# A change to a kernel

A Trainium2 kernel in raw Bass. Each change is traced through the code before it is run; then its result is given, and at the end why.

## The inputs

From the reference program:

~~~python
D_MODEL = 1024
BATCH = 1
SEQ = 256
DEPTH = 2
DEC_BATCH = 8
DEC_SEQ = 8
PAST_LEN = 2048
PAGE_SIZE = 128
A_HEADS = 4
A_DK = 128
A_DV = 128
CONV_W = 4
A_CONV_DIM = A_HEADS * (2 * A_DK + A_DV)
A_GATE = A_HEADS * A_DV
B_HEADS = 4
B_DK = 128
B_DV = 128
B_QK = B_HEADS * B_DK
B_VD = B_HEADS * B_DV
ROPE_BASE = 10000.0
CHUNK = 64
C_HD = 64
C_HEADS = D_MODEL // C_HD
C_DECAY_LORA = 64
C_AAA_LORA = 64
C_GATE_LORA = 128
RWKV_GN_EPS = 64e-5
MEM_LEN = 256
X_HEADS = 4
X_HD = D_MODEL // X_HEADS
X_DIM = X_HEADS * X_HD
N_GROUPS = 4
EXP_PER_GROUP = 8
TOP_K_IN_GROUP = 2
EXP_FF = 256
N_AB = (DEPTH + 1) // 2
N_C = DEPTH // 2
AB_IN = A_CONV_DIM + 2 * A_HEADS + A_GATE + 2 * B_QK + 2 * B_VD
AB_MIX = A_HEADS * A_DV + B_HEADS * B_DV
DEEPNORM_ALPHA = (2.0 * DEPTH) ** 0.25
DEEPNORM_BETA = (8.0 * DEPTH) ** -0.25
LN_EPS = 1e-5
RMS_EPS = 1e-6
kernel_name = 'hybrid_deltanet_retention_rwkv7_hmoe_step'
F32 = jnp.float32
~~~

The reference program's inputs, by name, type and shape:

~~~text
x_prompt: float32 [1, 256, 1024]
x_sample: float32 [8, 8, 1024]
mem_prompt: float32 [1, 256, 1024]
cache_mem_k: float32 [2, 8, 256, 4, 256]
cache_mem_v: float32 [2, 8, 256, 4, 256]
state_conv_a: float32 [1, 8, 3, 1536]
state_delta: float32 [1, 8, 4, 128, 128]
state_ret: float32 [1, 8, 4, 128, 128]
state_shift_c: float32 [1, 8, 1024]
state_wkv: float32 [1, 8, 16, 64, 64]
ab_w_in: float32 [1, 1024, 4104]
ab_conv_w: float32 [1, 4, 1536]
ab_a_log: float32 [1, 4]
ab_dt_bias: float32 [1, 4]
ab_norm_w: float32 [1, 128]
ab_w_out: float32 [1, 1024, 1024]
c_mu: float32 [1, 6, 1024]
c_w_r: float32 [1, 1024, 1024]
c_w_k: float32 [1, 1024, 1024]
c_w_v: float32 [1, 1024, 1024]
c_w0: float32 [1, 1024]
c_w_w1: float32 [1, 1024, 64]
c_w_w2: float32 [1, 64, 1024]
c_a0: float32 [1, 1024]
c_w_a1: float32 [1, 1024, 64]
c_w_a2: float32 [1, 64, 1024]
c_w_g1: float32 [1, 1024, 128]
c_w_g2: float32 [1, 128, 1024]
c_k_k: float32 [1, 1024]
c_k_a: float32 [1, 1024]
c_r_k: float32 [1, 16, 64]
c_ln_w: float32 [1, 1024]
c_ln_b: float32 [1, 1024]
c_w_out: float32 [1, 1024, 1024]
x_w_q: float32 [2, 1024, 1024]
x_w_k: float32 [2, 1024, 1024]
x_w_v: float32 [2, 1024, 1024]
x_w_o: float32 [2, 1024, 1024]
moe_w_grp: float32 [2, 1024, 4]
moe_b_grp: float32 [2, 4]
moe_w_exp: float32 [2, 4, 1024, 8]
moe_b_exp: float32 [2, 4, 8]
moe_w1: float32 [2, 4, 8, 1024, 256]
moe_w3: float32 [2, 4, 8, 1024, 256]
moe_w2: float32 [2, 4, 8, 256, 1024]
ln_w: float32 [2, 3, 1024]
ln_b: float32 [2, 3, 1024]
~~~

## The kernel

This version passes the check below. Parts that the changes do not touch are left out, as marked.

~~~python
import contextlib
import numpy as np
import concourse.bass as bass
from concourse import mybir
F32 = mybir.dt.float32
I32 = mybir.dt.int32
ALU = mybir.AluOpType
ACT = mybir.ActivationFunctionType
AX = mybir.AxisListType.X
D = 1024
KT = D // 128
SEQ, SEQS, STEPS = 256, 8, 8
SAMPLE = SEQS * STEPS
TOK = SEQ + SAMPLE
# ... lines 15 to 28 left out
PAST = 2048
def constants():
# ... lines 31 to 40 left out
    for s in (1, 2, 4, 8, 16, 32):
        same = i[:, None] // (2 * s) == i[None, :] // (2 * s)
        parts[f"level{s}"] = same & (i[:, None] // s % 2 == 1) & (i[None, :] // s % 2 == 0)
        parts[f"upper{s}"] = np.tile(parts[f"level{s}"][0:64, 0:64].T, (2, 1))
# ... lines 45 to 47 left out
    parts["ident_chunk"] = np.tile(np.eye(64), (2, 1))
    parts["pair"] = i[:, None] // 64 == i[None, :] // 64
    half = 64
    inv = np.float32(10000.0) ** (-np.linspace(0.0, 1.0, half, dtype=np.float32))
    pos = np.concatenate([np.arange(256), PAST + np.arange(64) % 8, np.zeros(64)]).astype(np.float32)
# ... lines 53 to 69 left out
    at, cols = {}, 0
# ... lines 71 to 73 left out
        at[name] = (cols, a.shape[1])
# ... lines 75 to 80 left out
    def up(self, by=1):
        self.sent += by
        return self.sem, by
    def at(self, n):
        return self.sem, self.base + n
class Kernel:
    def __init__(self, nc, ins, outs, at, stack):
        self.nc, self.ins, self.outs, self.at, self.stack = nc, ins, outs, at, stack
# ... lines 89 to 95 left out
    def phase(self, *names):
        got = [self.sem(n) for n in names]
        for s in got:
            s.base = s.sent
        with self.nc.Block() as block:
            yield (block, *got)
    def sb(self, stack, name, shape, dt=F32):
        self.uid += 1
        return stack.enter_context(self.nc.sbuf_tensor(f"{name}_{self.uid}", shape, dt))
    def const(self, name, rows=128):
        a, n = self.at[name]
        return self.cst[0:rows, a:a + n]
def chain(eng, sig):
    def link(ins):
        ins.then_inc(*sig.up())
        eng.wait_ge(sig.sem, sig.sent)
# ... lines 112 to 116 left out
def weight_chunks(K):
    I = K.ins
    chunks, first = [], {}
# ... lines 120 to 143 left out
    I = K.ins
    up = [(lambda s, j=j: s.rearrange("p (k j f) -> p k j f", k=KT, j=2)[:, :, j, :],
           I[w][layer, g, e].rearrange("(k p) f -> p k f", p=128)) for j, w in enumerate(("moe_w1", "moe_w3"))]
# ... lines 147 to 154 left out
def run_ahead(K, sp, first, full, counts):
    for n, count in enumerate(counts):
        sp.wait_ge(*full.at(count))
# ... lines 158 to 162 left out
def transpose_phase(K, groups):
    nc = K.nc
    with K.phase("tr_full", "tr_act", "tr_dve") as (block, full, by_act, by_dve):
# ... lines 166 to 170 left out
        def _(pe):
            for n, (srcs, dst) in enumerate(groups):
                if n >= 4:
                    pe.wait_ge(*(by_act if n % 2 == 0 else by_dve).at((n - 4) // 2 + 1))
                for j, s in enumerate(srcs):
                    last = nc.tensor.transpose(view(n)[:, j, :], s, K.const("ident")[0:s.shape[0], 0:s.shape[0]])
                last.then_inc(*full.up())
        @block.scalar
        def _(act):
            for n in range(0, len(groups), 2):
                act.wait_ge(*full.at(n + 1))
                nc.scalar.copy(groups[n][1], view(n)).then_inc(*by_act.up())
        @block.vector
        def _(dve):
            for n in range(1, len(groups), 2):
                dve.wait_ge(*full.at(n + 1))
                nc.vector.tensor_copy(groups[n][1], view(n)).then_inc(*by_dve.up())
def token_major_phase(K, first, n_chunks, xT, tiles, dest, stores=(), stored_later=None,
# ... lines 189 to 191 left out
    with K.phase("mm_full", "mm_act", "mm_dve", "stored", "aside_step") as (
# ... lines 193 to 207 left out
            def _(pool):
                aside(pool, scaled)
# ... lines 210 to 223 left out
        def _(act):
            for n in range(0, len(units), 2):
                act.wait_ge(*full.at(n + 1))
                g, t = units[n]
                nc.scalar.copy(dest(g, t), K.ps[n % 4][0:tiles[t][1], :]).then_inc(*by_act.up())
        @block.vector
        def _(dve):
            for n in range(1, len(units), 2):
                dve.wait_ge(*full.at(n + 1))
                g, t = units[n]
                nc.vector.tensor_copy(dest(g, t), K.ps[n % 4][0:tiles[t][1], :]).then_inc(*by_dve.up())
# ... lines 235 to 238 left out
        def _(sp):
            run_ahead(K, sp, first, full, [4 * (g + 1) for g in range(n_chunks)])
# ... lines 241 to 254 left out
        def _(act):
            for f in range(0, 4 * n_chunks, 2):
                act.wait_ge(*full.at(f + 1))
                for dst, src in dest(f, K.ps[f % 4]):
                    last = nc.scalar.copy(dst, src)
                last.then_inc(*by_act.up())
        @block.vector
        def _(dve):
            for f in range(1, 4 * n_chunks, 2):
                dve.wait_ge(*full.at(f + 1))
                for dst, src in dest(f, K.ps[f % 4]):
                    last = nc.vector.tensor_copy(dst, src)
                last.then_inc(*by_dve.up())
# ... lines 268 to 274 left out
def row_broadcast(ap, rows=128):
# ... lines 276 to 280 left out
        last = nc.vector.bn_stats(stats[0:rows, h, :], K.x[0:rows, t, h * 512:(h + 1) * 512])
# ... lines 282 to 297 left out
            def _(sp):
                sp.dma_start(lnw[:, :], row_broadcast(K.ins["ln_w"][layer, which])).then_inc(*rows_in.up(16))
                sp.dma_start(lnb[:, :], row_broadcast(K.ins["ln_b"][layer, which])).then_inc(*rows_in.up(16))
                run_ahead(K, sp, first, full, [TILES, TILES])
# ... lines 302 to 315 left out
            def _(act):
                for t in range(TILES):
                    act.wait_ge(*var.at(t + 1))
                    nc.scalar.activation(mv[0:ROWS[t], t, 2:3], mv[0:ROWS[t], t, 1:2], ACT.Sqrt).then_inc(*std.up())
# ... lines 320 to 353 left out
    nc, I, O = K.nc, K.ins, K.outs
# ... lines 355 to 372 left out
        def _(dve):
            nc.vector.memset(raw[:, :, 0:3], 0.0)
        @block.tensor
        def _(pe):
            pe.wait_ge(*loaded.at(48))
            for t in range(TILES):
                for k in range(KT):
                    last = nc.tensor.matmul(K.ps[4][0:ROWS[t], 8 * t:8 * t + 8], K.xT[:, k, cols_of(t)],
                                            wab[:, k, :], start=(k == 0), stop=(k == KT - 1))
            last.then_inc(*full.up())
# ... lines 383 to 419 left out
        def _(pe):
            for f, (srcs, dst) in enumerate(groups):
                last = nc.tensor.transpose(K.ps[f % 4][:, f // 4 * 24:f // 4 * 24 + 24], srcs[0],
                                           K.const("ident")[0:24, 0:24])
            last.then_inc(*full.up())
        @block.vector
        def _(dve):
            dve.wait_ge(*full.at(1))
            for f, (srcs, dst) in enumerate(groups):
                src = K.ps[f % 4][:, f // 4 * 24:f // 4 * 24 + 24].rearrange("p (a b j) -> p a b j", a=1, b=SEQS)
                nc.vector.tensor_copy(dst, src)
# ... lines 431 to 458 left out
            def _(pool):
                nc.gpsimd.tensor_copy(last3[:, :, 0:3], raw[:, :, SEQ:SEQ + 3])
                nc.gpsimd.tensor_copy(last3[:, :, 3:27].rearrange("p f (b j) -> p f b j", b=SEQS),
                                      samples[:, :, :, STEPS:STEPS + 3])
            @block.scalar
            def _(act):
                for f in range(12):
                    act.wait_ge(*conv.at(f + 1))
                    nc.scalar.activation(place(f), place(f), ACT.Silu)
# ... lines 468 to 476 left out
            def _(sp):
                sp.dma_start(O[4][0, 0], tail[0:3, :]).then_inc(*stored.up(16))
                sp.dma_start(O[9][0].rearrange("b j n -> (b j) n"), tail[3:27, :]).then_inc(*stored.up(16))
                sp.wait_ge(*stored.at(32))
            @block.gpsimd
            def _(pool):
                for n, (i, h) in enumerate(heads):
                    if n >= 2:
                        pool.wait_ge(*summed.at(n - 1))
                    nc.gpsimd.tensor_tensor(sq[:, n % 2, :], kq[:, i, h, :], kq[:, i, h, :], ALU.mult
                                            ).then_inc(*sqd.up())
            @block.tensor
            def _(pe):
                for n in range(8):
                    pe.wait_ge(*sqd.at(n + 1))
                    if n >= 2:
                        pe.wait_ge(*rooted.at(n - 1))
                    nc.tensor.matmul(K.ps[n % 2][:, 0:TOK], K.const("ones"), sq[:, n % 2, :], start=True, stop=True
                                     ).then_inc(*summed.up())
# ... lines 496 to 517 left out
def ab_rotary(K, st, qk, kq):
    nc = K.nc
    with contextlib.ExitStack() as tmp:
        t1 = K.sb(tmp, "t1", [128, 8, 64])
        t2 = K.sb(tmp, "t2", [128, 8, 64])
# ... lines 523 to 544 left out
def invert_phase(K, low, T, R, work, units, levels):
    nc = K.nc
    c, y = work
    with K.phase("inv_cut", "inv_y", "inv_yc", "inv_d", "inv_t", "inv_r") as (block, cut, ys, yc, ds, ts, rs):
        steps = [(s, n) for s in levels for n in range(len(units)) if s in units[n][2]]
        prior = {}
# ... lines 551 to 553 left out
        def _(pool):
            for m, (s, n) in enumerate(steps):
                i, rows, _ = units[n]
                if m >= 2:
                    pool.wait_ge(*ys.at(m - 1))
                mask = K.const(f"level{s}")[0:rows, 0:rows].unsqueeze(1).broadcast_to([rows, 4, rows])
                nc.gpsimd.tensor_tensor(c[0:rows, m % 2, :, 0:rows], low[0:rows, i, :, 0:rows], mask, ALU.mult
                                        ).then_inc(*cut.up())
        @block.tensor
        def _(pe):
            for m, (s, n) in enumerate(steps):
                i, rows, _ = units[n]
                b = m % 2
                pe.wait_ge(*cut.at(m + 1))
                if prior[m] >= 0:
                    pe.wait_ge(*ts.at(prior[m] + 1))
                    pe.wait_ge(*rs.at(prior[m] + 1))
                if m >= 2:
                    pe.wait_ge(*yc.at(m - 1))
# ... lines 573 to 575 left out
                last.then_inc(*ys.up())
                pe.wait_ge(*yc.at(m + 1))
                if m >= 2:
                    pe.wait_ge(*ts.at(m - 1))
                    pe.wait_ge(*rs.at(m - 1))
# ... lines 581 to 586 left out
                last.then_inc(*ds.up())
        @block.scalar
        def _(act):
            for m, (s, n) in enumerate(steps):
                i, rows, _ = units[n]
                act.wait_ge(*ys.at(m + 1))
                if m >= 2:
                    act.wait_ge(*ds.at(m - 1))
                nc.scalar.copy(y[0:rows, m % 2, :, 0:rows],
                               K.ps[m % 2][0:rows, 0:4 * rows].rearrange("p (h n) -> p h n", h=4)).then_inc(*yc.up())
        @block.vector
        def _(dve):
            for m, (s, n) in enumerate(steps):
                i, rows, _ = units[n]
                dve.wait_ge(*ds.at(m + 1))
# ... lines 602 to 605 left out
def first_level(K, low, T, R, units):
    nc = K.nc
    with K.phase("vector_step") as (block, step):
        @block.vector
        def _(dve):
            link = chain(dve, step)
            for i, rows, _ in units:
                d = T[0:rows, i, :, 0:rows]
                mask = K.const("level1")[0:rows, 0:rows].unsqueeze(1).broadcast_to([rows, 4, rows])
# ... lines 615 to 620 left out
def ab_scan(K, st, kq, v, kd, ab, o):
    nc, I, O = K.nc, K.ins, K.outs
    qkd = K.sb(st, "qkd", [128, TILES, 8, 128])
    R = K.sb(st, "R", [128, TILES, 4, 128])
# ... lines 625 to 630 left out
    with contextlib.ExitStack() as tmp:
# ... lines 632 to 639 left out
        T = K.sb(tmp, "T", [128, TILES, 4, 128])
# ... lines 641 to 645 left out
            def _(sp):
                sp.dma_start(arow[:, 0:4], row_broadcast(I["ab_a_log"][0])).then_inc(*loaded.up(16))
                sp.dma_start(arow[:, 4:8], row_broadcast(I["ab_dt_bias"][0])).then_inc(*loaded.up(16))
# ... lines 649 to 790 left out
    nc, I, O = K.nc, K.ins, K.outs
    with contextlib.ExitStack() as tmp:
        S = K.sb(tmp, "S", [128, 8, 128])
# ... lines 794 to 797 left out
def ab_chunk(K, n, kq, v, kd, qkd, R, egc, nbeg, total, o, S, vn, r_):
    nc, I, O = K.nc, K.ins, K.outs
    sample = n == 4
    t, off = (2, 0) if sample else (n // 2, 64 * (n % 2))
    sl = slice(off, off + 64)
    c = slice(AT[t] + off, AT[t] + off + 64)
    with contextlib.ExitStack() as tmp:
        if sample:
            ab_sample_states(K, tmp, kq)
        with K.phase("ks_full", "r_done", "vn_full", "vn_done", "o_full", "o_scaled", "o_done", "su_full",
# ... lines 808 to 810 left out
            def _(pe):
# ... lines 812 to 839 left out
                last.then_inc(*of.up())
# ... lines 841 to 847 left out
            def _(act):
                act.wait_ge(*vf.at(1))
                nc.scalar.copy(vn[sl, :, :], K.ps[3][sl, :].rearrange("p (h n) -> p h n", h=4)).then_inc(*vd.up())
# ... lines 851 to 856 left out
            def _(dve):
# ... lines 858 to 874 left out
                dve.wait_ge(*of.at(1))
# ... lines 876 to 886 left out
                def _(sp):
                    sp.wait_ge(*sd.at(1))
                    for q, i in ((0, 5), (1, 6)):
                        sp.dma_start(O[i][0, 0].rearrange("h k v -> k h v"), S[:, 4 * q:4 * q + 4, :]
                                     ).then_inc(*out.up(16))
                    sp.wait_ge(*out.at(32))
        if sample:
            ab_sample_update(K, tmp, kd, v, vn, total)
def ab_sample_states(K, tmp, kq):
    nc, I = K.nc, K.ins
    K.byst = K.sb(tmp, "byst", [128, 8, 2, SAMPLE])
    K.state = K.sb(tmp, "state", [128, 2, SEQS, 128])
    with K.phase("st_in0", "st_in1", "st_full", "st_done") as (block, in0, in1, full, done):
        ins = (in0, in1)
        @block.sync
        def _(sp):
            for h in range(8):
                if h >= 2:
                    sp.wait_ge(*full.at(h - 1))
                src = I["state_delta" if h < 4 else "state_ret"][0, :, h % 4].rearrange("b k v -> k b v")
                sp.dma_start(K.state[:, h % 2, :, :], src).then_inc(*ins[h % 2].up(16))
        @block.tensor
        def _(pe):
            for h in range(8):
# ... lines 911 to 913 left out
                bank = K.ps[h % 2][:, 0:2 * SAMPLE].rearrange("p (i c) -> p i c", i=2)
# ... lines 915 to 920 left out
        def _(act):
            for h in range(8):
                act.wait_ge(*full.at(h + 1))
                nc.scalar.copy(K.byst[:, h, :, :], K.ps[h % 2][:, 0:2 * SAMPLE].rearrange("p (i c) -> p i c", i=2)
                               ).then_inc(*done.up())
def ab_sample_update(K, tmp, kd, v, vn, total):
    nc, I, O = K.nc, K.ins, K.outs
# ... lines 928 to 979 left out
    nc, I = K.nc, K.ins
# ... lines 981 to 988 left out
            def _(sp):
                for t in range(TILES):
                    sp.dma_start(gate[0:ROWS[t], t, :], K.scratch["gate"][cols_of(t), :]).then_inc(*loaded.up(16))
                sp.dma_start(nw[:, :], row_broadcast(I["ab_norm_w"][0])).then_inc(*loaded.up(16))
# ... lines 993 to 1036 left out
    K.caches_in = [[K.sem(f"{n}_in{i}") for i in range(CACHES)] for n in ("keys", "values")]
# ... lines 1038 to 1056 left out
    nc, I, O = K.nc, K.ins, K.outs
# ... lines 1058 to 1062 left out
            def _(act):
                act.dma_start(mem[:, :, :], I["mem_prompt"][0].rearrange("(t p) n -> p t n", p=128)
                              ).then_inc(*loaded.up(16))
                act.wait_ge(*loaded.at(16))
# ... lines 1067 to 1084 left out
def attend_prompt(K, layer, qT, kT, v, oT, caches, stored):
    nc = K.nc
    with contextlib.ExitStack() as tmp:
# ... lines 1088 to 1093 left out
            def _(sp):
                for b in range(CACHES):
                    for which in range(2):
                        load_cache(K, sp, layer, b, which, caches, K.caches_in[which])
            @block.gpsimd
            def _(pool):
                nc.gpsimd.memset(qT[:, :, TOK:WIDE], 0.0)
# ... lines 1101 to 1121 left out
            def _(act):
                for n in range(8):
                    act.wait_ge(*maxed.at(n + 1))
                    nc.scalar.activation(p[:, n, :], K.ps[n][:, 0:MEM], ACT.Exp,
                                         scale=XSCALE, bias=col[:, 1, n:n + 1], accum_out=col[:, 2, n:n + 1]
                                         ).then_inc(*exped.up())
        transpose_phase(K, [([p[:, 4 * q + j, m * 128:(m + 1) * 128] for j in range(4)],
                             pT[:, m, 4 * q:4 * q + 4, :]) for m in range(2) for q in range(2)])
        with K.phase("mm_full", "mm_act") as (block, full, by_act):
            @block.sync
            def _(sp):
                sp.wait_ge(*stored.at(32))
# ... lines 1134 to 1144 left out
            def _(act):
                for f in range(KT):
                    act.wait_ge(*full.at(f + 1))
                    nc.scalar.copy(oT[:, f, 0:SEQ], K.ps[f % 4][:, 0:SEQ]).then_inc(*by_act.up())
def attend_samples(K, layer, qT, oT, caches):
    nc = K.nc
    kc, vc = caches
    with contextlib.ExitStack() as tmp:
# ... lines 1153 to 1158 left out
        with K.phase("kt_full", "kt_act", "kt_dve", "sc_full", "max_done", "exp_done", "p_done", "pt_full",
# ... lines 1160 to 1165 left out
            def _(sp):
                for b in range(CACHES, SEQS + 2):
# ... lines 1168 to 1170 left out
                    if b - 2 >= CACHES:
                        sp.wait_ge(*of.at(b - 2 - CACHES + 1))
                        load_cache(K, sp, layer, b - 2, 1, caches, vin)
            @block.tensor
            def _(pe):
# ... lines 1176 to 1205 left out
                def outputs(b):
# ... lines 1207 to 1216 left out
                    last.then_inc(*of.up())
# ... lines 1218 to 1239 left out
            def _(act):
# ... lines 1241 to 1247 left out
                def copy_outputs(b):
                    act.wait_ge(*of.at(b + 1))
                    if b >= 2:
                        act.wait_ge(*otf.at(b - 1))
                    nc.scalar.copy(o[:, b % 2, :], K.ps[6][:, 0:256]).then_inc(*oa.up())
                copy_keys(0)
                for b in range(SEQS):
# ... lines 1255 to 1264 left out
                    if b >= 2:
                        act.wait_ge(*of.at(b - 1))
# ... lines 1267 to 1302 left out
def moe(K, layer):
    with contextlib.ExitStack() as st:
        R = {"slot": K.sb(st, "slot", [128, TILES, 2]), "rows": K.sb(st, "rows", [128, 4, TOK]),
# ... lines 1306 to 1313 left out
def route(K, tmp, layer, R):
    nc, I = K.nc, K.ins
    T = TILES
# ... lines 1317 to 1331 left out
    with K.phase("loaded", "ab_full", "r_exp", "vector_step", "r_sub", "r_sel", "r_pos", "r_cols", "r_rows", "r_copied",
# ... lines 1333 to 1354 left out
        def _(pe):
# ... lines 1356 to 1369 left out
            last.then_inc(*pos.up())
# ... lines 1371 to 1377 left out
        def _(act):
            act.wait_ge(*sub.at(1))
            nc.scalar.activation(a[:, :, :], a[:, :, :], ACT.Exp)
            nc.scalar.activation(m[:, 5, :], m[:, 4, :], ACT.Exp).then_inc(*exped.up())
        @block.vector
        def _(dve):
            link = chain(dve, step)
            tt = nc.vector.tensor_tensor
            def wide(col, n):
# ... lines 1387 to 1410 left out
            tt(m[:, 4, :], m[:, 3, :], m[:, 2, :], ALU.subtract).then_inc(*sub.up())
# ... lines 1412 to 1415 left out
            tt(sel[2][:, :, :], sel[0][:, :, :], sel[1][:, :, :], ALU.add).then_inc(*seld.up())
# ... lines 1417 to 1426 left out
            dve.wait_ge(*pos.at(1))
# ... lines 1428 to 1452 left out
    I = K.ins
    E = Experts()
    E.R = R
# ... lines 1456 to 1462 left out
    E.up = [K.ring[:, E.slot[2 * j], :].rearrange("p (k i f) -> p k i f", k=KT, i=2) for j in range(2)]
# ... lines 1464 to 1498 left out
        def _(pe):
            over = pe.value_load(R["over"][0:1, 0:1], min_val=0, max_val=1)
            with pe.If(over < 1):
                few_tensor(K, E, pe)
            with pe.Else():
                all_tensor(K, E, pe)
        @block.scalar
        def _(act):
            over = act.value_load(R["over"][0:1, 0:1], min_val=0, max_val=1)
            with act.If(over < 1):
                few_scalar(K, E, act)
            with act.Else():
                all_scalar(K, E, act)
        @block.vector
        def _(dve):
            over = dve.value_load(R["over"][0:1, 0:1], min_val=0, max_val=1)
            with dve.If(over < 1):
                few_vector(K, E, dve)
            with dve.Else():
                all_vector(K, E, dve)
# ... lines 1519 to 1603 left out
def few_scalar(K, E, act):
# ... lines 1605 to 1612 left out
    def turned(p):
        act.wait_ge(sig["e_turned"], p + 1)
        nc.scalar.copy(E.hT[:, :, :], K.ps[5][:, 0:FF].rearrange("p (f s) -> p f s", f=2)).then_inc(sig["e_ht"], 1)
    def rows(p):
        act.wait_ge(E.down_read.sem, p * 2 + (E.down_read.base + 2))
        nc.scalar.copy(E.y[:, 0:512], K.ps[6][:, :]).then_inc(sig["e_y_act"], 1)
# ... lines 1619 to 1635 left out
def few_vector(K, E, dve):
    nc, sig, R = K.nc, E.sig, E.R
# ... lines 1638 to 1657 left out
    def product(p):
        dve.wait_ge(sig["e_silu"], p + 1)
        v.tensor_tensor(E.h[:, :], E.hs[:, :], K.ps[5][:, FF:2 * FF], ALU.mult).then_inc(sig["e_hidden"], 1)
    def spread(p, wait):
        for i in range(2):
            last = v.scalar_tensor_tensor(E.spread[:, 1 + i, :], R["rows"][:, i, :], E.index[:, 0:1],
                                          R["rows"][:, 2 + i, :], ALU.is_equal, ALU.mult)
# ... lines 1665 to 1692 left out
def all_tensor(K, E, pe):
    nc, sig = K.nc, E.sig
    zero = E.zero
    pe.sem_inc(sig["a_y_full"], 1)
    pe.wait_ge(sig["a_zeroed"], 1)
    for t in range(TILES):
        for half in range(2):
            nc.tensor.matmul(total_bank(K, t, half), zero[:, 0:ROWS[t]], zero[:, :], start=True, stop=False,
                             skip_group_check=True)
    with pe.Fori(0, PAIRS) as it:
        for j in range(2):
# ... lines 1704 to 1712 left out
            pe.sem_inc(E.up_read.sem, 1)
# ... lines 1714 to 1723 left out
            pe.sem_inc(E.down_read.sem, 1)
    for t in range(TILES):
        for half in range(2):
# ... lines 1727 to 1738 left out
def all_vector(K, E, dve):
    nc, sig = K.nc, E.sig
    nc.vector.memset(E.zero[:, :], 0.0).then_inc(sig["a_zeroed"], 1)
    dve.sem_inc(sig["a_h_read"], 1)
    dve.sem_inc(sig["a_hidden"], 1)
# ... lines 1744 to 1754 left out
def moe_norm(K, st, layer):
    nc, I = K.nc, K.ins
    with contextlib.ExitStack() as tmp:
        lnw, lnb = K.sb(tmp, "lnw", [128, D]), K.sb(tmp, "lnb", [128, D])
        stats, mv = K.sb(tmp, "stats", [128, 2, 6]), K.sb(tmp, "mv", [128, TILES, 4])
        late = K.sb(tmp, "late", [SAMPLE, 512])
        with K.phase("loaded", "ln_var", "ln_std", "vector_step", "late_copied") as (
                block, rows_in, var, std, step, copied):
            @block.sync
            def _(sp):
                sp.dma_start(lnw[:, :], row_broadcast(I["ln_w"][layer, 2])).then_inc(*rows_in.up(16))
                sp.dma_start(lnb[:, :], row_broadcast(I["ln_b"][layer, 2])).then_inc(*rows_in.up(16))
            @block.scalar
            def _(act):
                nc.scalar.copy(late[:, :], total_bank(K, 2, 1)).then_inc(*copied.up())
                for t in range(TILES):
                    act.wait_ge(*var.at(t + 1))
                    nc.scalar.activation(mv[0:ROWS[t], t, 2:3], mv[0:ROWS[t], t, 1:2], ACT.Sqrt).then_inc(*std.up())
            @block.vector
            def _(dve):
                link = chain(dve, step)
# ... lines 1776 to 1781 left out
                        last = nc.vector.scalar_tensor_tensor(xs, xs, ALPHA, src, ALU.mult, ALU.add)
                    link(last)
                    if t == 0:
                        dve.wait_ge(*rows_in.at(32))
                    norm_tile(K, dve, link, std, var, t, ROWS[t], stats, mv, lnw, lnb)
C_HEADS = 16
def rwkv_mixer(K):
    nc, I, O = K.nc, K.ins, K.outs
    rwkv_project(K)
    with contextlib.ExitStack() as st:
# ... lines 1792 to 1802 stand in the diff
    tiles = [(AT[t], ROWS[t]) for t in range(TILES)]
    with contextlib.ExitStack() as st:
        shift = K.sb(st, "shift", [SEQS, D])
        cols = K.sb(st, "cols", [48, 128])
        shT = K.sb(st, "shT", [128, KT, SEQS])
        mu = K.sb(st, "mu", [128, 6, KT])
        xx = K.sb(st, "xx", [128, KT, TOK])
        mixes = K.sb(st, "mix", [128, 2, KT, TOK])
        outs = K.sb(st, "out", [128, 2, TILES, D])
        hT = K.sb(st, "hT", [128, TOK])
        l1 = {"w": K.sb(st, "w1", [128, KT, 64]), "a": K.sb(st, "a1", [128, KT, 64]),
              "g": K.sb(st, "g1", [128, KT, 128])}
        l2 = {"w": K.sb(st, "w2", [64, D]), "a": K.sb(st, "a2", [64, D]), "g": K.sb(st, "g2", [128, D])}
        row = {"w": K.sb(st, "w0", [128, D]), "a": K.sb(st, "a0", [128, D])}
        with K.phase("loaded", "stored") as (block, loaded, shifted):
# ... lines 1818 to 1832 left out
        transpose_phase(K, [([shift[:, (4 * q + j) * 128:(4 * q + j + 1) * 128] for j in range(4)],
                             shT[:, 4 * q:4 * q + 4, :]) for q in range(2)]
                        + [([cols[:, :]], mu[:, :, :].rearrange("p i k -> p (i k)").unsqueeze(1))])
        with K.phase("z_done") as (block, done):
            @block.vector
            def _(dve):
# ... lines 1839 to 1842 left out
                ds = xx[:, :, SEQ:TOK].rearrange("p k (b s) -> p k b s", b=SEQS)
                for k in range(KT):
                    nc.vector.tensor_tensor(ds[:, k, :, 1:8], xs[:, k, :, 0:7], xs[:, k, :, 1:8], ALU.subtract)
                nc.vector.tensor_tensor(ds[:, :, :, 0], shT[:, :, :], xs[:, :, :, 0], ALU.subtract)
# ... lines 1847 to 1873 left out
            def _(dve):
                mixture(0)
# ... lines 1876 to 1882 left out
def rwkv_low_rank(K, index, n, inner, mix, out, hT, l1, l2, row, stores, stored, aside, before):
    nc = K.nc
    m = 128 if n == "g" else 64
    with K.phase("l1_full", "l1_done", "l2_full", "l2_done", "l2_step", "aside_step") as (
            block, f1, d1, f2, d2, step, scaled):
        if aside:
            @block.gpsimd
            def _(pool):
                aside(pool, scaled)
# ... lines 1892 to 1904 left out
        def _(act):
            act.wait_ge(*f1.at(1))
            nc.scalar.activation(hT[0:m, :], K.ps[0][0:m, 0:TOK], inner).then_inc(*d1.up())
            for t in range(TILES):
                r = ROWS[t]
                if n == "g":
                    act.wait_ge(*f2.at(t + 1))
                    for g in range(2):
                        last = nc.scalar.copy(out[0:r, t, g * 512:(g + 1) * 512], K.ps[1 + 2 * t + g][0:r, :])
                    last.then_inc(*d2.up())
                else:
                    act.wait_ge(*step.at(t + 1))
                    nc.scalar.activation(out[0:r, t, :], out[0:r, t, :], ACT.Sigmoid).then_inc(*d2.up())
        if n != "g":
            @block.vector
            def _(dve):
                for t in range(TILES):
                    r = ROWS[t]
                    dve.wait_ge(*f2.at(t + 1))
                    for g in range(2):
                        c = slice(g * 512, (g + 1) * 512)
                        last = nc.vector.tensor_tensor(out[0:r, t, c], K.ps[1 + 2 * t + g][0:r, :],
                                                       row[n][0:r, c], ALU.add)
                    last.then_inc(*step.up())
        @block.sync
        def _(sp):
            sp.wait_ge(*d2.at(TILES))
            for dst, src in stores:
                sp.dma_start(dst, src).then_inc(*stored.up(16))
# ... lines 1934 to 1940 stand in the diff
    names = ["r", "k", "v", "w", "a"]
    d = {n: K.sb(st, "in_" + n, [128, D]) for n in names}
    bonus = K.sb(st, "bonus", [128, C_HEADS])
    ec = K.sb(st, "ec", [128, KT, 8])
    y = d["w"]
    with contextlib.ExitStack() as outer:
        ktr = K.sb(outer, "ktr", [128, KT, 2, rows])
        bkn = K.sb(outer, "bkn", [128, KT, 2, rows])
# ... lines 1949 to 1955 stand in the diff
                rwkv_chunk(K, tmp, t, chunk, d, ec, ktr, mats, H, y, byst if t == 2 else None)
            if t == 2:
                rwkv_sample_update(K, d, ec, S, mats)
    if t == 1:
        rwkv_prompt_state(K, H)
    rwkv_output(K, t, d, bonus, y, yT)
def rwkv_factors(K, tmp, t, d, bonus, ec, ktr, bkn):
    nc, I = K.nc, K.ins
    rows, kind = ROWS[t], tile_kind(t)
    r = slice(0, rows)
    kt = K.sb(tmp, "kt", [128, D])
    t1 = K.sb(tmp, "t1", [128, D])
# ... lines 1968 to 1974 stand in the diff
        @block.sync
        def _(sp):
            for n in d:
                sp.dma_start(d[n][r, :], K.scratch[n][cols_of(t), :]).then_inc(*loaded.up(16))
            for n, src in (("k_k", I["c_k_k"][0]), ("k_a", I["c_k_a"][0]),
                           ("r_k", I["c_r_k"][0].rearrange("h n -> (h n)"))):
                sp.dma_start(vec[n][:, :], row_broadcast(src)).then_inc(*loaded.up(16))
        @block.tensor
        def _(pe):
            pe.wait_ge(*lw.at(1))
# ... lines 1985 to 1992 left out
        def _(act):
# ... lines 1994 to 1998 left out
            for g in range(2):
                c = slice(g * 512, (g + 1) * 512)
                nc.scalar.activation(y_neg[r, c], K.ps[g][r, :], ACT.Exp, scale=-1.0)
                last = nc.scalar.activation(y_pos[r, c], K.ps[g][r, :], ACT.Exp)
# ... lines 2003 to 2006 left out
        def _(dve):
# ... lines 2008 to 2011 left out
            link(nc.vector.tensor_tensor(kt[r, :], d["k"][r, :], vec["k_k"][r, :], ALU.mult))
            link(nc.vector.tensor_tensor(t1[r, :], kt[r, :], kt[r, :], ALU.mult))
            nc.vector.tensor_reduce(ss[r, 0, :], h3(t1), AX, ALU.add).then_inc(*rooted.up())
            nc.vector.scalar_tensor_tensor(t2[r, :], d["a"][r, :], -1.0, vec["k_a"][r, :], ALU.add, ALU.mult)
            dve.wait_ge(*by_act.at(1))
            link(nc.vector.reciprocal(ss[r, 2, :], ss[r, 1, :]))
            link(nc.vector.scalar_tensor_tensor(d["k"][r, :], t2[r, :], 1.0, d["k"][r, :], ALU.add, ALU.mult))
            link(nc.vector.tensor_tensor(h3(kt), h3(kt), ss[r, 2, :].unsqueeze(2).broadcast_to([rows, C_HEADS, 64]),
                                         ALU.mult))
            link(nc.vector.tensor_tensor(t1[r, :], d["r"][r, :], d["k"][r, :], ALU.mult))
            link(nc.vector.tensor_tensor(t1[r, :], t1[r, :], vec["r_k"][r, :], ALU.mult))
# ... lines 2023 to 2025 left out
            for g in range(2):
                c = slice(g * 512, (g + 1) * 512)
                last = nc.vector.scalar_tensor_tensor(d["w"][r, c], d["w"][r, c], -1.0, K.ps[g][r, :],
                                                      ALU.mult, ALU.add)
            last.then_inc(*kkd.up())
            nc.vector.tensor_tensor(d["a"][r, :], d["a"][r, :], y_neg[r, :], ALU.mult)
            nc.vector.tensor_tensor(d["k"][r, :], d["k"][r, :], y_neg[r, :], ALU.mult)
            nc.vector.tensor_tensor(d["r"][r, :], d["r"][r, :], y_pos[r, :], ALU.mult)
            dve.wait_ge(*by_act.at(4))
            nc.vector.tensor_tensor(kt[r, :], kt[r, :], d["w"][r, :], ALU.mult)
    groups = []
    for q in range(2):
        for src, dst, i in ((kt, ktr, 0), (d["r"], ktr, 1), (d["a"], bkn, 0), (d["k"], bkn, 1)):
# ... lines 2039 to 2045 stand in the diff
    chunks = [slice(64 * c, 64 * c + 64) for c in range(rows // 64)]
    mats = {n: K.sb(tmp, "m_" + n, [128, 2, 8, 64]) for n in ("n", "rb", "rk", "R")}
    with contextlib.ExitStack() as t2:
# ... lines 2049 to 2055 stand in the diff
            def _(pe):
                for half in range(2):
                    for h in range(8):
                        f = 4 * half + h // 2
                        k = slice(64 * (h % 2), 64 * (h % 2) + 64)
                        c = slice(h // 2 * 128, h // 2 * 128 + 128)
                        for sl in chunks:
                            for i in range(2):
                                last = nc.tensor.matmul(K.ps[4 * half + 2 * (h % 2) + i][sl, c], bkn[k, f, i, sl],
                                                        ktr[k, f, :, sl], start=True, stop=True)
                    last.then_inc(*full.up())
            @block.vector
            def _(dve):
                for half in range(2):
                    dve.wait_ge(*full.at(half + 1))
                    for i, j, dst, mask in ((0, 0, up, "above"), (0, 1, mats["rb"], "upto"),
                                            (1, 0, mats["n"], "above"), (1, 1, mats["rk"], "upto")):
                        m = K.const(f"{mask}_chunk_{kind}")[r, :].unsqueeze(1).broadcast_to([rows, 4, 64])
                        for e in range(2):
                            src = K.ps[4 * half + 2 * e + i][r, :].rearrange("p (h j n) -> p h j n", h=4, j=2)
                            if dst is up:
                                nc.vector.scalar_tensor_tensor(dst[r, half, e::2, :], src[:, :, j, :], -1.0, m,
# ... lines 2078 to 2139 stand in the diff
            for m, (s, half) in enumerate(steps):
                if m < len(steps) - 2:
                    dve.wait_ge(*ds.at(2 + 2 * m + 2))
# ... lines 2143 to 2149 stand in the diff
    sl = slice(64 * chunk, 64 * chunk + 64)
    with contextlib.ExitStack() as t2:
        u = K.sb(t2, "u", [128, D])
        s = K.s_all if t == 2 else K.sb(t2, "s", [128, D])
        change = K.sb(t2, "change", [128, KT, 128])
        with K.phase("u_full", "u_act", "u_dve", "s_full", "s_act", "s_dve", "y_full", "h_full", "vector_step") as (
                block, uf, ua, ud, sf, sa, sd, yf, hf, step):
            def from_state(bank, half, p, i):
                f = 4 * half + p
                out = bank[sl, p * 128:(p + 1) * 128]
# ... lines 2160 to 2162 left out
                elif not first:
                    nc.tensor.matmul(out, ktr[:, f, i, sl], H[:, f, :], start=True, stop=False,
                                     skip_group_check=True)
            def columns(half, h):
                return slice(512 * half + 64 * h, 512 * half + 64 * h + 64)
            @block.tensor
            def _(pe):
                for half in range(2):
                    bank = K.ps[4 * half]
                    for p in range(4):
                        from_state(bank, half, p, 0)
                        for h in (2 * p, 2 * p + 1):
                            last = nc.tensor.matmul(bank[sl, h * 64:h * 64 + 64], mats["n"][sl, half, h, :],
                                                    d["v"][sl, columns(half, h)], start=first, stop=True,
                                                    skip_group_check=True)
                    last.then_inc(*uf.up())
                for half in range(2):
                    pe.wait_ge(*(ud if half else ua).at(1))
                    for h in range(8):
                        last = nc.tensor.matmul(K.ps[4 * half + 1][sl, h * 64:h * 64 + 64],
                                                mats["R"][sl, half, h, :], u[sl, columns(half, h)],
                                                start=True, stop=True)
                    last.then_inc(*sf.up())
                for half in range(2):
                    pe.wait_ge(*(sd if half else sa).at(1))
                    if t < 2:
                        for p in range(4):
                            c = slice(512 * half + p * 128, 512 * half + p * 128 + 128)
                            out = K.ps[4 * half + 3][:, p * 128:(p + 1) * 128]
                            nc.tensor.matmul(out, d["a"][sl, c], s[sl, c], start=True, stop=False)
                            last = nc.tensor.matmul(out, d["k"][sl, c], d["v"][sl, c], start=False, stop=True)
                        last.then_inc(*hf.up())
                    bank = K.ps[4 * half + 2]
                    for p in range(4):
                        from_state(bank, half, p, 1)
                        for h in (2 * p, 2 * p + 1):
                            out, c = bank[sl, h * 64:h * 64 + 64], columns(half, h)
                            nc.tensor.matmul(out, mats["rb"][sl, half, h, :], s[sl, c], start=first, stop=False,
# ... lines 2201 to 2205 left out
            def _(act):
                act.wait_ge(*uf.at(1))
                nc.scalar.copy(u[sl, 0:512], K.ps[0][sl, :]).then_inc(*ua.up())
                act.wait_ge(*sf.at(1))
                nc.scalar.copy(s[sl, 0:512], K.ps[1][sl, :]).then_inc(*sa.up())
# ... lines 2211 to 2214 left out
            def _(dve):
                link = chain(dve, step)
                dve.wait_ge(*uf.at(2))
                nc.vector.tensor_copy(u[sl, 512:D], K.ps[4][sl, :]).then_inc(*ud.up())
                dve.wait_ge(*sf.at(2))
                nc.vector.tensor_copy(s[sl, 512:D], K.ps[5][sl, :]).then_inc(*sd.up())
# ... lines 2221 to 2239 left out
    K.s_all = K.sb(outer, "s_all", [128, D])
    S = K.sb(outer, "S", [128, SEQS, KT, 128])
# ... lines 2242 to 2247 left out
            def _(sp):
                for b in range(SEQS):
                    if b >= 2:
                        sp.wait_ge(*arrived[b % 2].at(32 * (b // 2)))
                    load_states(K, sp, S[:, b, :, :], b, arrived[b % 2])
            @block.gpsimd
            def _(pool):
                nc.gpsimd.memset(S[0:64, :, :, 64:128], 0.0).then_inc(*zlow.up())
# ... lines 2256 to 2308 left out
def rwkv_sample_update(K, d, ec, S, mats):
    nc, I, O = K.nc, K.ins, K.outs
    cut = [[mats[n][:, :, :, :].rearrange("p a h n -> p (a h n)") for n in pair] for pair in (("n", "rb"), ("rk", "R"))]
    with K.phase("cut_done", "ch_full", "ch_done", "stored", "vector_step") as (block, cd, chf, chd, stored, step):
        @block.sync
        def _(sp):
            for b in range(SEQS):
                sp.wait_ge(*chd.at(b + 1))
                for e in range(2):
                    dst = O[13][0, b].rearrange("(f e) v k -> e v f k", e=2)[e]
                    sp.dma_start(dst, S[64 * e:64 * e + 64, b, :, 64 * e:64 * e + 64]).then_inc(*stored.up(16))
            sp.wait_ge(*stored.at(32 * SEQS))
# ... lines 2321 to 2365 left out
        S = K.sb(tmp, "S", [128, KT, 128])
# ... lines 2367 to 2369 left out
            def _(sp):
                for e in range(2):
                    dst = O[8][0, 0].rearrange("(f e) v k -> e v f k", e=2)[e]
                    sp.dma_start(dst, S[64 * e:64 * e + 64, :, 64 * e:64 * e + 64]).then_inc(*out.up(16))
                sp.wait_ge(*out.at(32))
def rwkv_output(K, t, d, bonus, y, yT):
    nc, I = K.nc, K.ins
    rows = ROWS[t]
# ... lines 2378 to 2385 left out
            def _(sp):
                sp.dma_start(g[r, :], K.scratch["g"][cols_of(t), :]).then_inc(*loaded.up(16))
                sp.dma_start(w[:, :], row_broadcast(I["c_ln_w"][0])).then_inc(*loaded.up(16))
                sp.dma_start(b[:, :], row_broadcast(I["c_ln_b"][0])).then_inc(*loaded.up(16))
            @block.scalar
            def _(act):
                act.wait_ge(*var.at(1))
                nc.scalar.activation(s[r, 1, :], s[r, 1, :], ACT.Sqrt, scale=1.0 / 64, bias=K.epsg[r, 0:1]
                                     ).then_inc(*std.up())
# ... lines 2395 to 2421 left out
def inference_step(nc, ins, outs, at, probe=None):
    stack = contextlib.ExitStack()
    with stack:
        K = Kernel(nc, ins, outs, at, stack)
        K.scratch = {n: nc.dram_tensor("scratch_" + n, (TOK, D), F32, kind="Internal").ap()
                     for n in ("gate", "r", "k", "v", "w", "a", "g")}
        K.scratch["gates"] = nc.dram_tensor("scratch_gates", (EXPERTS, TOK), F32, kind="Internal").ap()
        K.scratch["cols"] = nc.dram_tensor("scratch_cols", (4, TOK), F32, kind="Internal").ap()
        K.cst = K.sb(stack, "cst", [128, ins["constants"].shape[1]])
        K.x = K.sb(stack, "x", [128, TILES, D])
        K.xT = K.sb(stack, "xT", [128, KT, TOK])
        K.ring = K.sb(stack, "ring", [128, RING, SLOT])
        K.eps6, K.eps5, K.epsg = (K.sb(stack, "eps", [128, 1]) for _ in range(3))
        K.ps = [stack.enter_context(nc.psum_tensor(f"bank{b}", [128, 512], F32)) for b in range(8)]
        K.arrived = [stack.enter_context(nc.semaphore(f"weights_arrived{b}")) for b in range(RING)]
        K.chunks, K.first = weight_chunks(K)
        total = [0] * RING
        K.arrival = []
# ... lines 2440 to 2454 left out
            def _(dve):
                nc.vector.memset(K.eps6[:, :], 1e-6)
                nc.vector.memset(K.eps5[:, :], LN_EPS)
                nc.vector.memset(K.epsg[:, :], GN_EPS)
# ... lines 2459 to 2477 left out
        def _(sp):
            for t in range(2):
                sp.dma_start(K.outs[0][0, t * 128:(t + 1) * 128, :], K.x[:, t, :]).then_inc(*out.up(16))
            sp.dma_start(K.outs[1].rearrange("b s d -> (b s) d"), K.x[0:SAMPLE, 2, :]).then_inc(*out.up(16))
            sp.wait_ge(*out.at(48))
# ... lines 2483 to 2486 left out
    table, at = constants()
# ... lines 2488 to 2494 left out
~~~

## The check

Each version is built for the chip and then run in the instruction-level simulator with its race detector on. The run must end, and the outputs must be finite and agree with the reference within bounds. A version can fail by a data race, a semaphore race, a deadlock, NaN or inf, wrong values, a read of memory that it has not written, or a refusal by the build. The simulator fills memory that was never written with NaN and refuses most reads of bytes that still belong to an earlier tile. The race detector takes semaphore waits and drains, with what follows from them, as order. Queue order serves between TensorE's matmuls and transposes, except in the row-tile case below; on another engine it does not order a compute instruction's write after an earlier compute instruction's read, whatever the distance. It also counts as data races, when nothing orders them, two engines on one PSUM bank and 32-partition quadrant, reads included; two matmuls from different row tiles of one tiling mode into one bank and quadrant; and two Pool instructions in which different Q7 cores both read or both write the same 16 partitions, the cores being counted from each operand's start partition. A wait on an engine's compute instruction covers its earlier compute instructions. Most reads of SBUF or PSUM bytes last written under another tensor's name are refused, padding included.

## Change 1, to the kernel above

~~~diff
--- before.py
+++ after.py
@@ -1792,11 +1792,19 @@
         yT = K.sb(st, "yT", [128, KT, TOK])
         prompt = contextlib.ExitStack()
         H = K.sb(prompt, "H", [128, KT, 128])
+        wide = {n: K.sb(prompt, "wide_" + n, [128, 2, 8, 128]) for n in ("cut", "y", "R")}
+        with K.phase() as (block,):
+            for engine, names in ((block.gpsimd, ("cut",)), (block.vector, ("y", "R"))):
+                @engine
+                def _(eng):
+                    for n in names:
+                        eng.memset(wide[n][0:64, :, :, 64:128], 0.0)
+                        eng.memset(wide[n][64:128, :, :, 0:64], 0.0)
         for t in range(TILES):
             if t == 2:
                 prompt.close()
             with contextlib.ExitStack() as tt:
-                rwkv_tile(K, tt, t, H, yT)
+                rwkv_tile(K, tt, t, H, yT, wide if t < 2 else None)
         add_and_norm_phase(K, K.first["c_out"], yT, 1, 0)
 def rwkv_project(K):
     nc, I, O = K.nc, K.ins, K.outs
@@ -1934,7 +1942,7 @@
             before(sp, index)
             if n == "g":
                 before(sp, index + 1)
-def rwkv_tile(K, st, t, H, yT):
+def rwkv_tile(K, st, t, H, yT, wide):
     nc, I, O = K.nc, K.ins, K.outs
     rows, kind = ROWS[t], tile_kind(t)
     r = slice(0, rows)
@@ -1949,7 +1957,7 @@
         with contextlib.ExitStack() as tmp:
             rwkv_factors(K, tmp, t, d, bonus, ec, ktr, bkn)
         with contextlib.ExitStack() as tmp:
-            mats = rwkv_matrices(K, tmp, t, ktr, bkn)
+            mats = rwkv_matrices(K, tmp, t, ktr, bkn, wide)
             if t == 2:
                 byst, S = rwkv_sample_states(K, tmp, ktr)
             for chunk in range(2 if t < 2 else 1):
@@ -1968,7 +1976,7 @@
     t2 = K.sb(tmp, "t2", [128, D])
     vec = {n: K.sb(tmp, "vec_" + n, [128, D]) for n in ("k_k", "k_a", "r_k")}
     ss = K.sb(tmp, "ss", [128, 3, C_HEADS])
-    y_neg, y_pos = K.sb(tmp, "neg", [128, D]), K.sb(tmp, "pos", [128, D])
+    y_neg, y_pos = vec["k_k"], K.sb(tmp, "pos", [128, D])
     h3 = lambda a: a[r, :].rearrange("p (h n) -> p h n", h=C_HEADS)
     with K.phase("loaded", "f_lw", "sum_full", "f_kk", "scalar_step", "vector_step", "f_root") as (
             block, loaded, lw, summed, kkd, by_act, by_dve, rooted):
@@ -2039,7 +2047,7 @@
             groups.append(([src[r, (4 * q + j) * 128:(4 * q + j + 1) * 128] for j in range(4)],
                            dst[:, 4 * q:4 * q + 4, i, :]))
     transpose_phase(K, groups)
-def rwkv_matrices(K, tmp, t, ktr, bkn):
+def rwkv_matrices(K, tmp, t, ktr, bkn, wide):
     nc = K.nc
     rows, kind = ROWS[t], tile_kind(t)
     r = slice(0, rows)
@@ -2049,7 +2057,7 @@
         up = K.sb(t2, "up", [128, 2, 8, 64])
         T = K.sb(t2, "T", [128, 2, 8, 64])
         R = mats["R"]
-        cut = K.sb(t2, "cut", [128, 2, 8, 64])
+        cut = None if wide else K.sb(t2, "cut", [128, 2, 8, 64])
         y = K.sb(t2, "y", [128, 2, 8, 64])
         with K.phase("int_full") as (block, full):
             @block.tensor
@@ -2078,62 +2086,83 @@
                                                                ALU.mult, ALU.mult)
                             else:
                                 nc.vector.tensor_tensor(dst[r, half, e::2, :], src[:, :, j, :], m, ALU.mult)
-        rwkv_invert(K, t, chunks, up, T, R, cut, y)
+        rwkv_invert(K, t, wide, up, T, R, cut, y)
     return mats
-def rwkv_invert(K, t, chunks, up, T, R, cut, y):
+def rwkv_invert(K, t, wide, up, T, R, cut, y):
     nc = K.nc
     rows = ROWS[t]
     r = slice(0, rows)
     levels = [2, 4, 8, 16, 32] if t < 2 else [2, 4]
     steps = [(s, half) for s in levels for half in range(2)]
     bank = lambda b: K.ps[b][r, :].rearrange("p (h n) -> p h n", h=8)
-    with K.phase("inv_cut", "inv_y", "inv_yc", "inv_d", "inv_t", "inv_r", "vector_step") as (
-            block, cutd, ys, yc, ds, ts, rs, step):
-        def product(b, lhsT, rhs, half):
+    blocks = [(slice(0, 64), slice(0, 64)), (slice(64, 128), slice(64, 128))]
+    narrow = {"cut": cut, "y": y, "R": R}
+    def stationary(name, half, h):
+        return wide[name][:, half, h, :] if wide else narrow[name][r, half, h, :]
+    with K.phase("inv_cut", "inv_y", "inv_yc", "inv_d", "inv_t", "inv_r", "inv_rw", "vector_step") as (
+            block, cutd, ys, yc, ds, ts, rs, rw, step):
+        def product(b, name, rhs, half):
             for h in range(8):
-                for sl in chunks:
-                    last = nc.tensor.matmul(K.ps[b][sl, 64 * h:64 * h + 64], lhsT(half, h, sl), rhs(half, h, sl),
-                                            start=True, stop=True)
+                last = nc.tensor.matmul(K.ps[b][r, 64 * h:64 * h + 64], stationary(name, half, h), rhs(h),
+                                        start=True, stop=True)
             return last
-        of = lambda m: lambda half, h, sl: m[sl, half, h, :]
         @block.gpsimd
         def _(pool):
             for m, (s, half) in enumerate(steps):
                 if m >= 2:
                     pool.wait_ge(*ys.at(m - 1))
-                mask = K.const(f"upper{s}")[r, :].unsqueeze(1).broadcast_to([rows, 8, 64])
-                nc.gpsimd.tensor_tensor(cut[r, half], up[r, half], mask, ALU.mult).then_inc(*cutd.up())
+                if wide:
+                    for p, c in blocks:
+                        mask = K.const(f"upper{s}")[p, :].unsqueeze(1).broadcast_to([64, 8, 64])
+                        last = nc.gpsimd.tensor_tensor(wide["cut"][p, half, :, c], up[p, half], mask, ALU.mult)
+                    last.then_inc(*cutd.up())
+                else:
+                    mask = K.const(f"upper{s}")[r, :].unsqueeze(1).broadcast_to([rows, 8, 64])
+                    nc.gpsimd.tensor_tensor(cut[r, half], up[r, half], mask, ALU.mult).then_inc(*cutd.up())
         @block.tensor
         def _(pe):
             for half in range(2):
-                pe.wait_ge(*rs.at(half + 1))
-                product(4 + half, of(R), lambda half, h, sl: K.const("ident_chunk")[sl, :], half).then_inc(*ds.up())
+                pe.wait_ge(*rw.at(half + 1))
+                product(4 + half, "R", lambda h: K.const("ident_chunk")[r, :], half).then_inc(*ds.up())
             for level in range(len(levels)):
                 for half in range(2):
                     m = 2 * level + half
                     pe.wait_ge(*cutd.at(m + 1))
                     pe.wait_ge(*ts.at(m + 1))
-                    product(half, of(cut), of(T), half).then_inc(*ys.up())
+                    product(half, "cut", lambda h: T[r, half, h, :], half).then_inc(*ys.up())
                 for half in range(2):
                     m = 2 * level + half
                     pe.wait_ge(*yc.at(m + 1))
                     pe.wait_ge(*rs.at(m + 1))
-                    product(2 + half, of(y), of(R), half).then_inc(*ds.up())
+                    product(2 + half, "y", lambda h: R[r, half, h, :], half).then_inc(*ds.up())
                     if level < len(levels) - 1:
-                        product(4 + half, of(R), of(y), half).then_inc(*ds.up())
+                        pe.wait_ge(*rw.at(m + 1))
+                        product(4 + half, "R", lambda h: y[r, half, h, :], half).then_inc(*ds.up())
         @block.scalar
         def _(act):
             for m, (s, half) in enumerate(steps):
                 act.wait_ge(*ys.at(m + 1))
+                if wide:
+                    for p, c in blocks:
+                        nc.scalar.copy(wide["y"][p, half, :, c], bank(half)[p])
                 nc.scalar.copy(y[r, half], bank(half)).then_inc(*yc.up())
         @block.vector
         def _(dve):
             link = chain(dve, step)
+            def widen(half, count):
+                dve.wait_ge(*rs.at(count))
+                if wide:
+                    for p, c in blocks:
+                        last = nc.vector.tensor_copy(wide["R"][p, half, :, c], R[p, half])
+                    last.then_inc(*rw.up())
+                else:
+                    dve.sem_inc(*rw.up())
             ident = K.const("ident_chunk")[r, :].unsqueeze(1).broadcast_to([rows, 8, 64])
             mask = K.const("upper1")[r, :].unsqueeze(1).broadcast_to([rows, 8, 64])
             for half in range(2):
                 link(nc.vector.tensor_tensor(R[r, half], up[r, half], mask, ALU.mult))
                 nc.vector.tensor_tensor(R[r, half], ident, R[r, half], ALU.subtract).then_inc(*rs.up())
+                widen(half, half + 1)
             for half in range(2):
                 dve.wait_ge(*ds.at(half + 1))
                 nc.vector.tensor_copy(T[r, half], bank(4 + half)).then_inc(*ts.up())
@@ -2143,7 +2172,10 @@
                     nc.vector.tensor_tensor(T[r, half], T[r, half], bank(4 + half), ALU.subtract).then_inc(*ts.up())
                 else:
                     dve.wait_ge(*ds.at(2 + 2 * (len(steps) - 2) + m - len(steps) + 3))
+                dve.wait_ge(*rw.at(m + 1))
                 nc.vector.tensor_tensor(R[r, half], R[r, half], bank(2 + half), ALU.subtract).then_inc(*rs.up())
+                if m < len(steps) - 2:
+                    widen(half, m + 3)
 def rwkv_chunk(K, tmp, t, chunk, d, ec, ktr, mats, H, y, byst):
     nc = K.nc
     first = t == 0 and chunk == 0
~~~

### Trace

1. The hunks in order.
- `rwkv_mixer`: three new tiles `wide_cut`, `wide_y`, `wide_R`, each [128, 2, 8, 128] fp32, on the `prompt` stack. A new phase zeroes their off-diagonal blocks, `cut` on Pool, `y` and `R` on DVE. `wide` is passed for t < 2.
- `rwkv_tile`, `rwkv_matrices`: pass `wide` on; the narrow `cut` exists only for t = 2.
- `rwkv_factors`: `y_neg` becomes `vec["k_k"]` instead of its own tile.
- `rwkv_invert`: new semaphore `inv_rw` (`rw`); `product` issues one matmul per head over all rows into banks 0 to 5; Pool writes `wide["cut"]`, ACT writes `wide["y"]`, DVE `widen` writes `wide["R"]`.

2. The zeroing phase. `@engine` calls the function at once, as every `@block.x` closure over loop variables in this kernel requires, so `names` is bound correctly. Each tile gets `[0:64, :, :, 64:128]` and `[64:128, :, :, 0:64]`. Do the two Pool memsets collide under the Q7 rule? The Trainium skill, "GPSIMD Engine Reference", assigns core k to partitions 16k to 16k+15 and warns that consecutive Pool instructions are no barrier. Under the Q7 rule the check counts a race only when different cores both read or both write the same 16 partitions. The two memsets write 0 to 63 and 64 to 127, which are disjoint. The later Pool writes to partitions 64 to 127 also start at 64, so the same counted cores serve them. The diagonal blocks get written in `rwkv_invert` before any matmul, traced below.

3. Space. `wide` adds 3 × 2 × 8 × 128 × 4 = 24576 bytes per partition while t < 2. Dropping `neg` returns 4096 bytes in `rwkv_factors`, dropping `cut` returns 4096 in `rwkv_matrices`. `prompt.close()` frees `wide` before the large sample tile `S` is made. `RING`, `SLOT` and the width of `cst` are left out, so the total cannot be formed.

4. The alias `y_neg = vec["k_k"]`. Accesses to those bytes:
- SP: `dma_start(vec[n][:, :], ...)` counted on `loaded`.
- DVE read: `link(tensor_tensor(kt, d["k"], vec["k_k"], mult))`.
- ACT write: `activation(y_neg[r, c], K.ps[g][r, :], ACT.Exp, scale=-1.0)`.
- DVE reads of `y_neg` near the end.
The reads use the same tensor name, so no stale-name refusal arises. Is the ACT write ordered after the DVE read of `k_k`? DVE does the `kt` product under `link`, then `t1`, then `tensor_reduce(ss[r, 0, :], ...).then_inc(*rooted.up())`, and later `dve.wait_ge(*by_act.at(1))` before reading `ss[r, 1, :]`. So ACT's first `by_act` increment is the root of `ss[r, 0]`, which needs a wait on `rooted`. The Exp pair is followed by `last = ...` and DVE's last wait is `by_act.at(4)`, so the counts rise from the root at 1 to the `d["w"]` exponential at 4. ACT's lines 1994 to 1998, before the loop, are left out. The printed counts place the first increment, and with it the `rooted` wait, ahead of the Exp loop or at its start; they do not prove it. With `rooted` waited before the loop, the wait covers DVE's earlier `k_k` read and the write is ordered.

5. Values of the wide product. For t < 2, `wide[name][:, half, h, :]` is a 128 × 128 block-diagonal stationary; the moving operand `T[r, half, h, :]` is [128, 64]; the output is `K.ps[b][r, 64h:64h+64]`. Output rows 0 to 63 contract only partitions 0 to 63, rows 64 to 127 only 64 to 127, which equals the two old chunk matmuls. Every matmul has `start=True, stop=True` on its own columns. `ident_chunk` is [128, 64]. For t = 2, `r` is 0:64 and the old single chunk was 0:64, so nothing changes.

6. Semaphore `rw`, t < 2, 10 steps. Increments: 1 and 2 in the initial loop, then one per m = 0..7, values 3..10; `widen(half, m + 3)` yields rw = m + 3. `rs` is 1, 2, then m + 3 at step m. `widen` waits `rs.at(m + 3)`, the subtract just issued, which closes the same-engine read after write of `R`. `dve.wait_ge(*rw.at(m + 1))` before the subtract: m = 0 needs 1, m = 5 needs 6 (widen of step 3, same half), m = 9 needs 10 (widen of step 7). It orders the overwrite of `R[r, half]` after the previous widen's read. PE waits `rw.at(half + 1)`, then `rw.at(m + 1)` for m ≤ 7. All values are reached, so no wait hangs.

7. Overwrite of `wide["R"]` at step m against PE's read in `product(4 + half, "R", ...)` at step m. DVE waits `ds.at(2 + 2 * m + 2)`: m = 0 gives 4, and `ds` runs 1, 2 (initial), 3 (bank 2), 4 (bank 4). Step 7 waits 18, the bank 5 product of level 3. That wait precedes `widen`, and it also follows PE's initial read. The last two steps wait 2 + 16 + m − 10 + 3 = 19 and 20, matching the two final products, and do not widen.

8. `wide["cut"]`. Pool waits `ys.at(m - 1)`, the product of step m − 2 that read the same half. The increment sits on the second of two instructions and covers the first by the check's rule. Do the two instructions share 16 partitions? The first reads `up[0:64]` and the mask on 0:64, the second reads and writes 64:128 only. All three operands of each start at the same partition.

9. `wide["y"]`. ACT waits `ys.at(m + 1)`, then copies `bank(half)[p]` to the same partitions, then the narrow `y` with `yc`. Is the write ordered after PE's reads of `wide["y"]` and `y` at step m − 2? Those matmuls precede the step m `cut` product in PE's queue, now all in full 128-row mode, and the `ys` wait covers earlier PE instructions. PE's rewrite of bank `half` at step m + 2 follows its wait `yc.at(m + 1)`, which covers all three ACT reads. Only ACT reads banks 0 and 1; DVE reads 2 to 5.

10. PE rewriting banks 2 to 5. Bank 2 + half at step m follows `rs.at(m + 1)`, the subtract of step m − 2 that read it. Bank 4 + half follows `ts.at(m + 1)`. Both stand in the loop.

11. t = 2: `dve.sem_inc(*rw.up())`. The Trainium skill, "PSUM — Partial Sum Buffer", warns that a sequencer-side increment is no completion signal. Here `dve.wait_ge(*rs.at(count))` comes first, so `R` is complete when it fires. With 4 steps `rw` reaches 1, 2, 3, 4; DVE waits 1..4, PE waits 1, 2, then 1, 2. `sent` advances by 4, so bases stay true.

12. Weighing. Steps 5 to 11 close on printed waits and the values are the same sums plus zeros. Two risks stay possible, neither shown: the ACT write into `vec["k_k"]`, the riskiest new access, and a space refusal. The first closes on `tensor_reduce(...).then_inc(*rooted.up())` with `by_act.at(1)` as ACT's earliest count, subject to the unprinted lines. The forecast is a pass.

Verdict before the run: it passes the check (chance of passing: 66 in 100).

### Result

The version passed the check.

## Why change 1 passed

A near version failed with a data race:

~~~text
RaceCondition: Single-core race (core 0)
WRITE(m_R_162) without proper synchronization with prior op READ(m_R_162) which is DVE instruction #1072, but this WRITE is only synchronized with DVE instructions through #1071.
Prior Instruction I-6796 : DVE TensorCopy wait:S[inv_r]>=22 out=[dt.float32@wide_R_141_set+1024:[[2048, 64], [128, 8], [1, 64]]] in=[dt.float32@m_R_162_set+512:[[1024, 64], [1, 512]]] 
Current Instruction I-6801 : DVE TensorTensor wait:S[inv_d]>=32 out=[dt.float32@m_R_162_set+512:[[1024, 128], [1, 512]]] in=[dt.float32@m_R_162_set+512:[[1024, 128], [1, 512]], dt.float32@bank3_set:[[512, 128], [1, 512]]] op=AluOpType.subtract  update:S[inv_r]++1
~~~

From that version to this one:

~~~diff
--- before.py
+++ after.py
@@ -2173,4 +2173,5 @@
                 else:
                     dve.wait_ge(*ds.at(2 + 2 * (len(steps) - 2) + m - len(steps) + 3))
+                dve.wait_ge(*rw.at(m + 1))
                 nc.vector.tensor_tensor(R[r, half], R[r, half], bank(2 + half), ALU.subtract).then_inc(*rs.up())
                 if m < len(steps) - 2:
~~~

The change adds a new reader of `R` on DVE: `widen` copies `R[p, half]` into `wide["R"]`, and the step two later overwrites the same half with `tensor_tensor(R[r, half], R[r, half], bank(2 + half), ALU.subtract)`. The check's rule decides it: outside TensorE, queue order does not order a compute instruction's write after an earlier compute instruction's read, whatever the distance.

`dve.wait_ge(*rw.at(m + 1))` supplies that order. `widen` at step m raises `rw` to m + 3, so step m waits for the widen of step m − 2, or for the initial widen of its half when m is 0 or 1. The increment sits on the second copy and covers the first.

The near version lacks only that line. Its message names the pair: I-6796, a DVE TensorCopy from `m_R_162` into `wide_R_141` on 64 partitions, and I-6801, the subtract of `bank3` that writes `m_R_162` at +512, which is half 1. That write waits only on `inv_d`. The `ds` count of a step with two products follows PE's `pe.wait_ge(*rw.at(m + 1))` and so carries the order; the last two steps have only the bank 2 or 3 product, with no `rw` wait ahead for that step. The pair is therefore likely the last step of tile 0 against the widen of step 7. Harm on the chip: not run.

The trace in hindsight. Step 6 decided it: it names `dve.wait_ge(*rw.at(m + 1))` as the order for the overwrite of `R[r, half]`, and its m = 9 case, needing 10 from the widen of step 7, is likely the pair in the near version's message. Step 12 ranked the `vec["k_k"]` alias as the riskiest access instead. Step 4 rested on ACT's left-out lines and inferred the `rooted` wait from counts; step 3 could not form the space total. The pass settles both for the check: no race was reported on the alias and the build found room.

To carry over. When a change adds a copy out of a tile that the same non-TensorE engine later overwrites, find for every trip, the last ones included, a semaphore wait that covers that copy, or an explicit drain, before the overwrite. A wait that reaches it through TensorE can drop out on the final trips, where a product is skipped.
